# A change to a kernel

A Trainium2 kernel in raw Bass. Each change is traced through the code before it is run; then its result is given, and at the end why.

## The inputs

From the reference program:

~~~python
D_MODEL = 1024
BATCH = 1
SEQ = 256
DEPTH = 2
DEC_BATCH = 8
DEC_SEQ = 4
PAST_LEN = 2048
PAGE_SIZE = 128
N_BRANCH = 4
BRANCH_WIDTH = D_MODEL // N_BRANCH
EPS = 1e-6
GLA_HEADS = 4
GLA_HEAD_K = BRANCH_WIDTH // GLA_HEADS // 2
GLA_HEAD_V = BRANCH_WIDTH // GLA_HEADS
GLA_GATE_RANK = 16
GLA_GATE_TAU = 16.0
GLA_CHUNK = 32
MLA_HEADS = 4
MLA_NOPE_DIM = 64
MLA_ROPE_DIM = 32
MLA_V_DIM = BRANCH_WIDTH // MLA_HEADS
MLA_Q_LORA = 256
MLA_KV_LORA = 128
ROPE_THETA = 10000.0
Q_BLOCK = 128
RWKV_HEADS = 4
RWKV_HEAD = BRANCH_WIDTH // RWKV_HEADS
RWKV_DECAY_LORA = 64
RWKV_A_LORA = 64
RWKV_GATE_LORA = 128
RWKV_LN_EPS = 64e-5
MLSTM_HEADS = 4
MLSTM_HEAD_QK = BRANCH_WIDTH // MLSTM_HEADS
MLSTM_HEAD_V = BRANCH_WIDTH // MLSTM_HEADS
MLSTM_CHUNK = 64
MEM_LEN = 256
CA_HEADS = 4
CA_HEAD_DIM = D_MODEL // CA_HEADS
D_FF = 2816
CONV_W = 3
GLA_SIZES = (GLA_HEADS * GLA_HEAD_K, GLA_HEADS * GLA_HEAD_K, GLA_HEADS * GLA_HEAD_V, GLA_GATE_RANK, GLA_HEADS * GLA_HEAD_V)
~~~

The reference program's inputs, by name, type and shape:

~~~text
x_prompt: float32 [1, 256, 1024]
x_sample: float32 [8, 4, 1024]
mem_prompt: float32 [1, 256, 1024]
cache_ckv: float32 [2, 160, 128, 128]
cache_kpe: float32 [2, 160, 128, 32]
page_table: int32 [8, 16]
cache_mem_k: float32 [2, 8, 256, 4, 256]
cache_mem_v: float32 [2, 8, 256, 4, 256]
state_gla: float32 [2, 8, 4, 32, 64]
state_rwkv: float32 [2, 8, 4, 64, 64]
state_rwkv_shift: float32 [2, 8, 1024]
state_mlstm_c: float32 [2, 8, 4, 64, 64]
state_mlstm_n: float32 [2, 8, 4, 64]
state_mlstm_m: float32 [2, 8, 4]
state_conv: float32 [2, 8, 2, 2816]
norm_pre_mix: float32 [2, 1024]
norm_post_mix: float32 [2, 1024]
norm_pre_ca: float32 [2, 1024]
norm_post_ca: float32 [2, 1024]
norm_pre_ffn: float32 [2, 1024]
norm_post_ffn: float32 [2, 1024]
w_in: float32 [2, 1024, 7352]
gla_w_gate2: float32 [2, 16, 128]
gla_b_gate: float32 [2, 128]
gla_norm: float32 [2, 64]
mla_norm_q: float32 [2, 256]
mla_norm_kv: float32 [2, 128]
mla_w_uq: float32 [2, 256, 384]
mla_w_uk: float32 [2, 4, 128, 64]
mla_w_uv: float32 [2, 4, 128, 64]
rwkv_mu: float32 [2, 1024]
rwkv_w0: float32 [2, 256]
rwkv_w2: float32 [2, 64, 256]
rwkv_a0: float32 [2, 256]
rwkv_a2: float32 [2, 64, 256]
rwkv_g2: float32 [2, 128, 256]
rwkv_k_k: float32 [2, 256]
rwkv_k_a: float32 [2, 256]
rwkv_r_k: float32 [2, 4, 64]
rwkv_ln_w: float32 [2, 256]
rwkv_ln_b: float32 [2, 256]
mlstm_i_bias: float32 [2, 4]
mlstm_f_bias: float32 [2, 4]
mlstm_norm: float32 [2, 256]
w_branch: float32 [2, 4, 256, 1024]
w_out: float32 [2, 1024, 1024]
ca_norm_mem: float32 [2, 1024]
ca_w_q: float32 [2, 1024, 1024]
ca_w_k: float32 [2, 1024, 1024]
ca_w_v: float32 [2, 1024, 1024]
ca_w_o: float32 [2, 1024, 1024]
ffn_w_up: float32 [2, 1024, 5632]
ffn_conv_w: float32 [2, 3, 2816]
ffn_conv_b: float32 [2, 2816]
ffn_w_down: float32 [2, 2816, 1024]
~~~

## The kernel

This version passes the check below. Parts that the changes do not touch are left out, as marked.

~~~python
from contextlib import ExitStack
import numpy as np
import concourse.bass as bass
from concourse import mybir
F32 = mybir.dt.float32
I32 = mybir.dt.int32
ALU = mybir.AluOpType
ACT = mybir.ActivationFunctionType
AX = mybir.AxisListType
P = 128
D = 1024
KD = D // P
L = 2
TP, NB, TS = 256, 8, 4
# ... lines 15 to 20 stand in the diff
KF = FF // P
MEM = 256
CH = 64
NCH = TP // CH
TT = [(0, 128), (128, 128), (256, NS)]
EXT = 1 + TP + NB * (1 + TS)
EXC = 2 + TP + NB * (2 + TS)
NEG = -1e30
DECAY = float(np.exp(-0.5))
SCALE_MLA = 96.0 ** -0.5
SCALE_CA = 256.0 ** -0.5
# ... lines 32 to 46 left out
NMAT = _v
# ... lines 48 to 54 stand in the diff
NCON = _v
SLOT = 16
RING = 5
GEMM_BANKS = 4
def plan():
    tiles, at = [], 0
    def add(stage, index, n, reader, hold=False):
        nonlocal at
        tiles.append((stage, index, at, n, reader))
        if not hold:
            at += n
# ... lines 66 to 88 left out
TILES, NBLOCK = plan()
# ... lines 90 to 98 left out
STAGES = {
# ... lines 100 to 104 left out
                     "post_ffn_done"),
# ... lines 106 to 114 stand in the diff
    "rwkv_tensor": ("rw_lora", "rw_kks", "rw_bonus", "rw_ut", "rw_mean", "rw_ss"),
# ... lines 116 to 120 left out
def program(nc, t_in, t_out):
    with ExitStack() as ctx:
# ... lines 123 to 125 left out
        def S(name):
            name = SERIES.get(name, name)
            if name not in sems:
                sems[name] = ctx.enter_context(nc.semaphore(name))
            return sems[name]
        def at(name, n=1):
            return S(name), n + PLACE.get(name, 0)
# ... lines 133 to 137 left out
        X = sb("x_residual", [P, KD, N])
        H = sb("h_normed", [P, KD, N])
        O = sb("o_branches", [P, KD, N])
        SQ = sb("squares", [P, KD, N])
# ... lines 142 to 148 left out
        ps = ctx.enter_context(nc.psum_tensor("banks", [P, 8, 512], F32))
        def carve(word, *shape):
            n = int(np.prod(shape))
            assert word + n <= WORK, (word, n)
            a = work[:, word:word + n]
            if len(shape) == 2:
                a = a.rearrange("p (a b) -> p a b", a=shape[0])
            elif len(shape) == 3:
                a = a.rearrange("p (a b c) -> p a b c", a=shape[0], b=shape[1])
            return a, word + n
        def C(name, n=None, rows=P, r0=0):
            n = {"ident": P, "ones": P}.get(name, 1) if n is None else n
            return con[r0:r0 + rows, CON[name]:CON[name] + n]
        def V(name, j=0, rows=P):
            return vec[0:rows, VEC[name] + j:VEC[name] + j + 1]
        def M(name, a, b, r0=0, r1=P):
# ... lines 165 to 178 stand in the diff
        g_t3, w0 = carve(w0, N)
        g_cum, w0 = carve(w0, N)
        g_eb, w0 = carve(w0, N)
        g_enb, w0 = carve(w0, N)
        g_ebe, w0 = carve(w0, N)
        g_q, w0 = carve(w0, N)
        g_k, w0 = carve(w0, N)
# ... lines 186 to 219 stand in the diff
        l_ie, w0 = carve(w0, EXT)
        l_me, w0 = carve(w0, EXT)
        l_b, w0 = carve(w0, N)
        l_nm, w0 = carve(w0, N)
        l_g, w0 = carve(w0, N)
        L_WE, L_EM, L_WI, L_SO = 0, N, 2 * N, 2 * N + NS
        l_rows, w0 = carve(w0, 2 * N + NS + NB)
        l_mo, w0 = carve(w0, 1 + NB)
        l_m0, w0 = carve(w0, NB)
        l_gw, w0 = carve(w0, 24)
        l_kw, w0 = carve(w0, 3, 256)
        l_w, w0 = carve(w0, 4, 416)
        l_vb, w0 = carve(w0, 4, NB * 64)
        l_c0, w0 = carve(w0, 2, NB * 64)
        l_n0, w0 = carve(w0, 2, NB)
        l_nbc, w0 = carve(w0, 2, NB, 64)
        l_so, w0 = carve(w0, 2, NB)
        l_qw, w0 = carve(w0, 2, NS)
        l_den, w0 = carve(w0, 2, N)
        l_h, w0 = carve(w0, 2, N)
        l_r, w0 = carve(w0, 2, N)
        l_cp, w0 = carve(w0, 2, 64)
        l_np, w0 = carve(w0, 2)
        r_tw, w0 = carve(0, N)
        r_sg, w0 = carve(w0, N)
        r_s, w0 = carve(w0, 2, N)
        r_a, w0 = carve(w0, 2, N)
        r_g, w0 = carve(w0, 2, N)
        r_kk, w0 = carve(w0, 2, N)
        r_t, w0 = carve(w0, 2, N)
        r_cs, w0 = carve(w0, 2, N)
        r_csx, w0 = carve(w0, 2, N)
        r_cse, w0 = carve(w0, 2, N)
        r_rk, w0 = carve(w0, 2, N)
        r_al, w0 = carve(w0, 2, N)
        r_be, w0 = carve(w0, 2, N)
        r_ka, w0 = carve(w0, 2, N)
        r_rh, w0 = carve(w0, 2, N)
        r_bo, w0 = carve(w0, 2, N)
        r_d = work[:, w0 - 5 * 2 * N:w0 - 5 * 2 * N + 8 * (EXT - 1)].rearrange("p (a b) -> p a b", a=8)
        r_tok, w0 = carve(w0, 4, 256)
        r_at, w0 = carve(w0, 4, P)
        r_tm, w0 = carve(w0, 4, P)
        r_tt, w0 = carve(w0, 4, P)
        r_x, w0 = carve(w0, 4, P)
        r_off, w0 = carve(w0, 4, P)
        r_bt, w0 = carve(w0, 4, P)
        r_rb, w0 = carve(w0, 4, P)
        r_rkm, w0 = carve(w0, 4, P)
        r_bv, w0 = carve(w0, 256)
        r_gt, w0 = carve(w0, 2, P)
        r_u, w0 = carve(w0, 256)
        r_st, w0 = carve(w0, 2, 64)
        r_s0, w0 = carve(w0, 2, NB * 64)
# ... lines 274 to 276 left out
        r_sh, _ = carve(w0, 8, 1 + NB)
# ... lines 278 to 297 stand in the diff
        f_s, w0 = carve(w0, KF, 2 * NB)
        f_o, w0 = carve(w0, KF, 2 * (1 + NB))
        def per_batch(ap, n):
            return ap.rearrange("p (b t) -> p b t", t=n)
        def smp(ap):
            return per_batch(ap[:, TP:N], TS)
# ... lines 304 to 324 left out
        def dma(eng, name, dst, src):
            dq[name] = dq.get(name, 0) + 16
            eng.dma_start(dst, src).then_inc(S(name), 16)
        with nc.Block() as block:
            @block.sync
            def _(sp):
                sp.dma_start(con[:, :], t_in["const"]).then_inc(S("load_once"), 16)
                sp.dma_start(X[:, :, :], t_in["x"]).then_inc(S("load_once"), 16)
                sp.dma_start(pages[:, :], t_in["pages"]).then_inc(S("load_once"), 16)
                sp.wait_ge(*at("load_once", 48))
        with nc.Fori(0, L) as layer:
# ... lines 336 to 345 left out
            with nc.Block() as block:
                @block.sync
                def _(sp):
                    def slot(s):
                        if s >= RING:
                            sp.wait_ge(*at("gemm_done", slot_done(s - RING)))
# ... lines 352 to 376 stand in the diff
                @block.gpsimd
                def _(pool):
                    dma(pool, "load_vec", vec[:, :], dram("vec"))
                    dma(pool, "load_mat", mat[:, :], dram("mat"))
# ... lines 381 to 385 left out
                    pool.wait_ge(*at("mla_norm"))
# ... lines 387 to 403 left out
                    dma(pool, "stores_rw", dram_out("rwkv_s"), r_s0[:, :, :])
                    dma(pool, "stores_rw", dram_out("rwkv_p"), r_st[:, :, :])
                    dma(pool, "stores_rw", dram_out("shift_ps"), r_sh[:, :, :])
# ... lines 407 to 422 stand in the diff
                    dma(pool, "stores_conv", dram_out("conv_ps"), f_o[:, :, :])
                    pool.wait_ge(*at("stores_conv", 16))
                @block.tensor
                def _(pe):
                    mm = nc.tensor.matmul
                    def add(out, lhs, rhs):
                        return mm(out, lhs, rhs, start=False, stop=True, skip_group_check=True)
                    def put(out, lhs, rhs):
                        return mm(out, lhs, rhs, start=True, stop=True, skip_group_check=True)
                    def turn(out, in_):
                        k = in_.shape[0]
                        return nc.tensor.transpose(out, in_, ident[0:k, 0:k])
# ... lines 435 to 442 left out
                    def gemm(g, rhs, lhs=None, width=N):
                        stage, _, first, n, _ = TILES[g]
# ... lines 445 to 532 left out
                    put(ps[:, 3, 0:N], C("ones"), SQ[:, 4, :]).then_inc(S("mla_ss"), 1)
                    pe.wait_ge(*at("mla_norm"))
# ... lines 535 to 541 left out
                    last.then_inc(S("mla_q"), 1)
                    pe.wait_ge(*at("mla_qn"))
# ... lines 544 to 546 left out
                    last.then_inc(S("mla_ql"), 1)
                    pe.wait_ge(*at("mla_qlc"))
                    for qt in range(2):
# ... lines 550 to 563 left out
                        for h in range(4):
                            for b in range(qt + 1):
                                last = mm(ps[:, 6, h * P:(h + 1) * P], m_cktok[:, b, :], m_pt[:, b, h, :],
# ... lines 567 to 593 stand in the diff
                    last.then_inc(S("mla_o"), 1)
                    pe.wait_ge(*at("ml_exp"))
                    pe.wait_ge(*at("mla_done"))
                    for i, (c0, n) in enumerate(TT):
# ... lines 598 to 610 left out
                    for h in range(4):
                        if h >= 2:
                            pe.wait_ge(*at("ml_w", h - 1))
                        bias, qk = ps[:, 4 + h % 2, :], ps[:, 6 + h % 2, :]
# ... lines 615 to 790 left out
                    pe.wait_ge(*at("mixed", KD))
                    sum_squares("mem", MEM)
                    pe.wait_ge(*at("mem_done"))
                    for g, t in tiles_of("mem_k"):
                        gemm(g, lambda k: c_mem[:, k, :], width=MEM)
                    for g, t in tiles_of("mem_v"):
# ... lines 797 to 806 left out
                    for qt in range(2):
# ... lines 808 to 812 left out
                        pe.wait_ge(*at("ca_pn", qt + 1))
# ... lines 814 to 818 left out
                        for h in range(4):
                            for j in range(2):
                                d = 2 * h + j
                                for b in range(2):
# ... lines 823 to 849 stand in the diff
                    sum_squares("pre_ffn")
                    pe.wait_ge(*at("pre_ffn_done"))
                    for g, t in tiles_of("ffn_a", "ffn_g"):
                        gemm(g, lambda k: H[:, k, :])
# ... lines 854 to 858 left out
                def _(act):
                    step = Steps(act, "act_step")
                    A = nc.scalar.activation
                    def copy(out, in_, signal=None):
                        step(A(out, in_, ACT.Copy), signal)
                    def wait(name, n=1):
                        act.wait_ge(*at(name, n))
# ... lines 866 to 902 left out
                    wait("mla_ss")
# ... lines 904 to 906 left out
                    wait("mla_ql")
                    copy(m_ql, ps[:, 0:4, 0:N], "mla_qlc")
                    for qt in range(2):
                        nk = (qt + 1) * P
                        wait("mla_max", qt + 1)
                        for h in range(4):
                            step(A(m_p[:, h, 0:nk], ps[:, h, 0:nk], ACT.Exp, bias=m_nm[:, h:h + 1], scale=SCALE_MLA,
                                   accum_out=m_sum[:, h:h + 1]), "mla_p" if h == 3 else None)
                        wait("mla_pt", qt + 1)
                        for b in range(qt + 1):
                            copy(m_pt[:, b, :, :], ps[:, 4 + b, :].rearrange("p (h t) -> p h t", h=4),
# ... lines 918 to 935 stand in the diff
                    step(A(l_t[0:4, :], l_t[0:4, :], ACT.Exp))
                    step(A(l_t[0:4, :], l_t[0:4, :], ACT.Ln, bias=one[0:4, :]), "ml_log")
                    wait("ml_rows")
                    step(A(l_rows[0:4, :], l_rows[0:4, :], ACT.Exp), "ml_exp")
# ... lines 940 to 1004 left out
                    wait("mixed", KD)
                    squares("mem", c_mem, MEM)
                    rstd("mem", MEM)
                    for g, t in tiles_of("mem_k"):
                        tile_ready(g)
                        copy(c_mkt[:, t[1], :], ps[:, g % GEMM_BANKS, 0:MEM], "bank_read_act")
                    for g, t in tiles_of("mem_v"):
# ... lines 1012 to 1025 left out
                    for qt in range(2):
                        wait("ca_max", qt + 1)
                        for h in range(4):
                            step(A(c_p[:, h, :], ps[:, h, 0:MEM], ACT.Exp, bias=c_nm[:, h:h + 1], scale=SCALE_CA,
                                   accum_out=c_sum[:, h:h + 1]), "ca_p" if h == 3 else None)
                        wait("ca_pt", qt + 1)
                        copy(c_pt, ps[:, 4:6, :].rearrange("p b (h t) -> p b h t", h=4), "ca_ptc")
# ... lines 1033 to 1048 stand in the diff
                    wait("post_ca_done")
                    squares("pre_ffn", X[:, :, :])
# ... lines 1051 to 1069 left out
                def _(dve):
                    step = Steps(dve, "dve_step")
                    v = nc.vector
                    def wait(name, n=1):
                        dve.wait_ge(*at(name, n))
                    def tt(out, a, b, op, signal=None):
                        step(v.tensor_tensor(out, a, b, op), signal)
                    def ts(out, a, s1, s2, op0, op1=None, signal=None):
                        if op1 is None:
                            step(v.tensor_scalar(out, a, s1, None, op0), signal)
                        else:
                            step(v.tensor_scalar(out, a, s1, s2, op0, op1), signal)
                    def stt(out, a, s, b, op0, op1, signal=None):
                        step(v.scalar_tensor_tensor(out, a, s, b, op0, op1), signal)
                    def copy(out, in_, signal=None):
                        step(v.tensor_copy(out, in_), signal)
                    def fill(out, value, signal=None):
                        step(v.memset(out, value), signal)
                    MUL, ADD, SUB, MAX, MIN = ALU.mult, ALU.add, ALU.subtract, ALU.max, ALU.min
# ... lines 1089 to 1148 left out
                    wait("mla_q")
                    copy(m_qn, ps[:, 2:4, 0:N])
                    tt(m_ta, ps[:, 4, 0:N], C("cos", N), MUL)
                    tt(m_tb, ps[:, 5, 0:N], C("sin", N), MUL)
# ... lines 1153 to 1165 stand in the diff
                        step(v.tensor_reduce(m_mx[:, :], ps[:, 0:4, 0:nk], AX.X, MAX))
                        ts(m_nm, m_mx, -SCALE_MLA, None, MUL, signal="mla_max")
                        wait("mla_p", qt + 1)
# ... lines 1169 to 1184 stand in the diff
                    stt(l_t[0:4, :], l_x[0:4, :], -1.0, l_x[0:4, :], MUL, MIN, "ml_abs")
                    fill(l_fe[0:4, :], NEG)
                    fill(l_ie[0:4, :], 0.0)
                    ts(ext_prompt(l_ie[0:4]), PR[0:4, MIX1, 0:TP], V("i_bias", 0, 4), None, ADD)
# ... lines 1189 to 1351 left out
                    for g, t in tiles_of("up"):
# ... lines 1353 to 1357 left out
                        if n:
                            tt(PR[:, d, :], PR[:, d, :], RS[:, :], ADD, "mixed" if n == 3 else None)
                    normed("mem", c_mem, c_mem, MEM)
                    residual("post_mix")
# ... lines 1362 to 1383 stand in the diff
                    for k in range(KF + 1):
# ... lines 1385 to 1396 left out
                        if k >= 1:
# ... lines 1398 to 1401 left out
                            c, src = f_c[:, j % 2, :], ps[:, g % GEMM_BANKS, :]
# ... lines 1403 to 1413 left out
        with nc.Block() as block:
            @block.sync
            def _(sp):
                sp.dma_start(t_out["y"], X[:, :, :]).then_inc(S("store_y"), 16)
                sp.wait_ge(S("store_y"), 16)
# ... lines 1419 to 1424 left out
def constants():
    c = np.zeros((P, NCON), np.float32)
    def put(name, a):
        c[:a.shape[0], CON[name]:CON[name] + a.shape[1]] = a
    i = np.arange(P)
    row, col = i[:, None], i[None, :]
# ... lines 1431 to 1439 left out
    for j in range(6):
# ... lines 1441 to 1443 left out
        if j == 0:
            put("level0", later.T * 1.0)
    put("bias_tok", np.where(col <= row, 0.0, NEG))
    m = np.zeros((P, 416))
# ... lines 1448 to 1455 stand in the diff
        c[h, at:at + 64] = 1
    put("batch", (np.arange(NS)[:, None] // TS == np.arange(NB)[None, :]) * 1.0)
    half = 16
    freq = (np.float32(10000.0) ** (-np.arange(half, dtype=np.float32) / np.float32(half))).astype(np.float32)
    pos = np.concatenate([np.arange(TP), PAGES * PAGE + np.arange(NS) % TS]).astype(np.float32)
    ang = (pos[None, :] * freq[:, None]).astype(np.float32).astype(np.float64)
    put("cos", np.tile(np.cos(ang), (8, 1)))
    put("sin", np.tile(np.concatenate([-np.sin(ang), np.sin(ang)]), (4, 1)))
# ... lines 1464 to 1482 left out
    kr = w[:, o_mla + 384:o_mla + 416]
# ... lines 1484 to 1503 left out
def kernel(**inputs):
# ... lines 1505 to 1522 left out
    for name, src in (("w0", "rwkv_w0"), ("a0", "rwkv_a0"), ("k_k", "rwkv_k_k"), ("k_a", "rwkv_k_a"), ("ln_w", "rwkv_ln_w"),
                      ("ln_b", "rwkv_ln_b"), ("ml_norm", "mlstm_norm"), ("norm_q", "mla_norm_q")):
# ... lines 1525 to 1543 left out
    mat("uk", i["mla_w_uk"].transpose(0, 1, 3, 2).reshape(L, 2, P, P).transpose(0, 2, 1, 3).reshape(L, P, 256))
    mat("uv", i["mla_w_uv"].transpose(0, 2, 1, 3).reshape(L, P, 256))
    mat("wa", i["rwkv_w2"])
    mat("wa", i["rwkv_a2"], 64)
# ... lines 1548 to 1558 stand in the diff
    a["shift"] = np.ascontiguousarray(i["state_rwkv_shift"].reshape(L, NB, 8, P).transpose(0, 3, 2, 1))
    a["ml_c"] = two(i["state_mlstm_c"])
    a["ml_n"] = np.ascontiguousarray(i["state_mlstm_n"].reshape(L, NB, 2, P).transpose(0, 3, 2, 1))
    a["ml_m"] = np.ascontiguousarray(i["state_mlstm_m"].transpose(0, 2, 1))
# ... lines 1563 to 1565 left out
    t_in = {k: nc.dram_tensor("in_" + k, t.shape, mybir.dt.from_np(t.dtype), kind="ExternalInput").ap()
# ... lines 1567 to 1573 left out
    ckv, kpe = tok(o["ckv"]), tok(o["kpe"])
# ... lines 1575 to 1578 left out
    mm = tok(o["ml_m_ps"])
# ... lines 1580 to 1590 left out
~~~

## The check

Each version is built for the chip and then run in the instruction-level simulator with its race detector on. The run must end, and the outputs must be finite and agree with the reference within bounds. A version can fail by a data race, a semaphore race, a deadlock, NaN or inf, wrong values, a read of memory that it has not written, or a refusal by the build. The simulator fills memory that was never written with NaN and refuses most reads of bytes that still belong to an earlier tile. The race detector takes semaphore waits and drains, with what follows from them, as order. Queue order serves between TensorE's matmuls and transposes, except in the row-tile case below; on another engine it does not order a compute instruction's write after an earlier compute instruction's read, whatever the distance. It also counts as data races, when nothing orders them, two engines on one PSUM bank and 32-partition quadrant, reads included; two matmuls from different row tiles of one tiling mode into one bank and quadrant; and two Pool instructions in which different Q7 cores both read or both write the same 16 partitions, the cores being counted from each operand's start partition. A wait on an engine's compute instruction covers its earlier compute instructions. Most reads of SBUF or PSUM bytes last written under another tensor's name are refused, padding included.

## Change 1, to the kernel above

~~~diff
--- before.py
+++ after.py
@@ -15,6 +15,7 @@
 NS = NB * TS
 N = TP + NS
 PAGES, PAGE = 16, 128
+KV_SLOTS = 4
 POOL = NB * PAGES * 5 // 4
 KEYS = PAGES * PAGE
 FF = 2816
@@ -48,7 +49,7 @@
 _v, CON = 0, {}
 for _name, _n in (("ident", 128), ("ones", 128), ("blk64", 128), ("upper", 128), ("strict", 128), ("upper_s", NS),
                   ("strict_s", NS), ("level", 6 * 128), ("level0", 128), ("bias_tok", 128), ("bias_m", 416),
-                  ("bias_own", NB * NS), ("sel_h", 4 * 128), ("sel_p", 2 * 128), ("batch", NB), ("cos", N), ("sin", N),
+                  ("bias_own", NS), ("bias_own_t", 128), ("sel_h", 4 * 128), ("sel_p", 2 * 128), ("batch", NB), ("cos", N), ("sin", N),
                   ("reset", N), ("reset_m", N), ("eps", 1), ("eps_r", 1), ("one", 1), ("kk_b", 1)):
     CON[_name] = _v
     _v += _n
@@ -106,9 +107,10 @@
     "gla_tensor": ("gla_z", "gla_turned", "gla_att", "gla_ds", "gla_o", "gla_ss"),
     "gla_scalar": ("gla_log", "gla_exp", "gla_sq", "gla_r"),
     "gla_vector": ("gla_abs", "gla_cum", "gla_k", "gla_kt", "gla_attm", "gla_state", "gla_done"),
-    "mla_tensor": ("mla_ss", "mla_q", "mla_ql", "mla_o"),
+    "mla_tensor": ("mla_ss", "mla_q", "mla_ql", "mla_own", "mla_o"),
+    "ca_vector": ("ca_sub_s", "ca_pn_s", "ca_pts"),
     "mla_scalar": ("mla_sq", "mla_r", "mla_qlc", "mla_done"),
-    "mla_vector": ("mla_norm", "mla_qn", "mla_qs"),
+    "mla_vector": ("mla_norm", "mla_qn", "mla_qs", "mla_own_max"),
     "mlstm_tensor": ("ml_turned", "ml_num", "ml_mean", "ml_ds", "ml_ss"),
     "mlstm_scalar": ("ml_log", "ml_exp", "ml_sq", "ml_r"),
     "mlstm_vector": ("ml_abs", "ml_rows", "ml_gw", "ml_k", "ml_h", "ml_c", "ml_state", "ml_done"),
@@ -165,14 +167,12 @@
             return mat[r0:r1, MAT[name] + a:MAT[name] + b]
         ident = C("ident")
         eps, eps_r, one = C("eps"), C("eps_r"), C("one")
-        kv, w0 = [], 0
-        for i in range(2):
-            a, w0 = carve(w0, PAGES, 256)
+        kv, kr, w0 = [], [], 0
+        for i in range(KV_SLOTS):
+            a, w0 = carve(w0, PAGES, P)
             kv.append(a)
-        kpe = []
-        for i in range(2):
-            a, w0 = carve(w0, 512)
-            kpe.append(a)
+            a, w0 = carve(w0, PAGES // 4, P)
+            kr.append(a)
         g0 = w0
         g_t1, w0 = carve(g0, N)
         g_t2, w0 = carve(w0, N)
@@ -186,34 +186,38 @@
         g_ke, w0 = carve(w0, N)
         g_ktok, w0 = carve(w0, 3, P)
         g_att, w0 = carve(w0, 3, 512)
-        g_vb, w0 = carve(w0, 4, NB * 64)
+        sqf = SQ[:, :, :].rearrange("p a b -> p (a b)")
+        g_vb = sqf[:, 0:4 * NB * 64].rearrange("p (h n) -> p h n", h=4)
         g_st, w0 = carve(w0, NCH + 1, 64)
         g_ra, w0 = carve(w0, 2, N)
         g_s0, w0 = carve(w0, NB, 64)
         g_s1, _ = carve(g0, NB, 64)
         m_cqn, w0 = carve(g0, 2, N)
+        m_qn, w0 = carve(w0, 2, N)
+        m_rr, w0 = carve(w0, 2, N)
+        m_ta, w0 = carve(w0, N)
+        m_tb, w0 = carve(w0, N)
+        m_kt, _ = carve(g0, 4, 512)
         m_ck, w0 = carve(w0, N)
         m_cktok, w0 = carve(w0, 3, P)
-        m_ta, w0 = carve(w0, N)
-        m_tb, w0 = carve(w0, N)
         m_kp, w0 = carve(w0, N)
-        m_qn, w0 = carve(w0, 2, N)
         m_qp, w0 = carve(w0, N)
         m_ql, w0 = carve(w0, 4, N)
-        m_qls, w0 = carve(w0, NB, 16)
-        m_qps, w0 = carve(w0, NB, 16)
+        m_qls, w0 = carve(w0, P)
+        m_qps, w0 = carve(w0, P)
         m_ol, w0 = carve(w0, 4, N)
         m_mx, w0 = carve(w0, 4)
         m_nm, w0 = carve(w0, 4)
         m_sum, w0 = carve(w0, 4)
         m_rec, w0 = carve(w0, 4)
-        m_diag, w0 = carve(w0, 16)
-        m_pts, w0 = carve(w0, 17 * 16)
-        m_rr, w0 = carve(w0, 2, N)
-        sqf = SQ[:, :, :].rearrange("p a b -> p (a b)")
         m_p = sqf[:, 0:1024].rearrange("p (h s) -> p h s", h=4)
         m_pt = sqf[:, 1024:2048].rearrange("p (b h t) -> p b h t", b=2, h=4)
-        m_ps = sqf[0:16, 0:KEYS + NS]
+        m_ps = [sqf[:, i * 512:(i + 1) * 512].rearrange("p (b g c) -> p b g c", b=2, c=16) for i in range(2)]
+        m_po = sqf[0:NS, 1024:1024 + P]
+        m_cm = sqf[:, 1152:1152 + P]
+        m_dg = sqf[:, 1280:1280 + P]
+        m_rc = sqf[:, 1408:1408 + P]
+        m_m = sqf[:, 1536:1540]
         l_x, w0 = carve(0, N)
         l_t, w0 = carve(w0, N)
         l_fe, w0 = carve(w0, EXT)
@@ -278,20 +282,18 @@
         c_mem, w0 = carve(0, KD, MEM)
         c_mkt, w0 = carve(w0, KD, MEM)
         c_mv, w0 = carve(w0, 2, D)
-        c_k, c_v = [], []
-        for i in range(2):
-            a, w0 = carve(w0, KD, MEM)
-            c_k.append(a)
-            a, w0 = carve(w0, 2, D)
-            c_v.append(a)
-        c_mx, w0 = carve(w0, 4)
+        c_kv = []
+        for i in range(4):
+            a, w0 = carve(w0, 2 * D)
+            c_kv.append(a)
+        c_pts, w0 = carve(w0, NB, 2, 16)
+        c_mx, w0 = carve(w0, 8)
         c_nm, w0 = carve(w0, 4)
-        c_sum, w0 = carve(w0, 4)
-        c_rec, w0 = carve(w0, 4)
+        c_sum, w0 = carve(w0, 8)
+        c_rec, w0 = carve(w0, 8)
         c_p = sqf[:, 0:1024].rearrange("p (h s) -> p h s", h=4)
         c_pt = sqf[:, 1024:2048].rearrange("p (b h t) -> p b h t", b=2, h=4)
-        c_ps = sqf[:, 0:MEM]
-        c_pts = sqf[:, 1024:1280].rearrange("p (b t) -> p b t", b=2)
+        c_ps = sqf[:, 0:NB * MEM].rearrange("p (b s) -> p b s", b=NB)
         f_f, w0 = carve(0, KF, N)
         f_a, w0 = carve(w0, 2, EXC)
         f_c, w0 = carve(w0, 2, EXC - 2)
@@ -352,25 +354,25 @@
                         src = t_in["w"][bass.ds(layer, 1), s].rearrange("o p a -> (o p) a")
                         sp.dma_start(ring[:, s % RING, :], src).then_inc(S(f"slot_full{s % RING}"), 16)
                     def cache(b):
-                        if b >= 2:
-                            sp.wait_ge(*at("mla_ol_s", b - 1))
+                        if b >= KV_SLOTS:
+                            sp.wait_ge(*at("mla_pv", (b - KV_SLOTS) // 2 + 1))
                         for p in range(PAGES):
                             page = sp.value_load(pages[0:1, b * PAGES + p:b * PAGES + p + 1],
                                                  min_val=0, max_val=POOL - 1)
-                            src = t_in["kv"][bass.ds(layer, 1), bass.ds(page, 1)].rearrange("o g p a -> (o g p) a")
-                            sp.dma_start(kv[b % 2][:, p, :], src).then_inc(S(f"kv_full{b % 2}"), 16)
-                            src = t_in["kpe"][bass.ds(layer, 1), bass.ds(page, 1)].rearrange("o g p a -> (o g p) a")
-                            q = p // 4
-                            sp.dma_start(kpe[b % 2][32 * q:32 * q + 32, p % 4 * P:(p % 4 + 1) * P], src)\
-                                .then_inc(S(f"kv_full{b % 2}"), 16)
+                            full = S(f"kv_full{b % KV_SLOTS}")
+                            src = t_in["pool_ckv"][bass.ds(layer, 1), bass.ds(page, 1)].rearrange("o g p a -> (o g p) a")
+                            sp.dma_start(kv[b % KV_SLOTS][:, p, :], src).then_inc(full, 16)
+                            src = t_in["pool_kpe"][bass.ds(layer, 1), bass.ds(page, 1)].rearrange("o g p a -> (o g p) a")
+                            r = slice(32 * (p % 4), 32 * (p % 4) + 32)
+                            sp.dma_start(kr[b % KV_SLOTS][r, p // 4, :], src).then_inc(full, 16)
                     n_in = tiles_of("gate")[0][1][2] // SLOT
                     for s in range(n_in):
                         slot(s)
-                    cache(0)
-                    cache(1)
+                    for b in range(KV_SLOTS):
+                        cache(b)
                     for s in range(n_in, n_in + RING):
                         slot(s)
-                    for b in range(2, NB):
+                    for b in range(KV_SLOTS, NB):
                         cache(b)
                     for s in range(n_in + RING, NSLOT):
                         slot(s)
@@ -407,16 +409,16 @@
                     pool.wait_ge(*at("rw_done"))
                     pool.wait_ge(*at("stores_rw", 48))
                     dma(pool, "load_mem", c_mem[:, :, :], t_in["mem"])
-                    for b in range(NB):
-                        if b >= 2:
-                            pool.wait_ge(*at("ca_o_s", b - 1))
-                        dma(pool, f"ca_k_full{b % 2}", c_k[b % 2][:, :, :], t_in["mem_k"][bass.ds(layer, 1), b].rearrange("o p a b -> (o p) a b"))
-                        dma(pool, f"ca_v_full{b % 2}", c_v[b % 2][:, :, :], t_in["mem_v"][bass.ds(layer, 1), b].rearrange("o (t p) d -> p (o t) d", p=P))
-                        if b == 1:
+                    for i in range(2 * NB):
+                        if i >= 4:
+                            pool.wait_ge(*at("ca_ss_s", i - 3) if i < 4 + NB else at("ca_o_s", i - 3 - NB))
+                        src = t_in["mem_k" if i < NB else "mem_v"][bass.ds(layer, 1), i % NB].rearrange("o p a -> (o p) a")
+                        dma(pool, f"ca_full{i % 4}", c_kv[i % 4][:, :], src)
+                        if i == 3:
                             read_done(pool, "mem_v")
                             dma(pool, "stores_mem", dram_out("mem_kt"), c_mkt[:, :, :])
                             dma(pool, "stores_mem", dram_out("mem_v"), c_mv[:, :, :])
-                    pool.wait_ge(*at("ca_oc", 2 + NB))
+                    pool.wait_ge(*at("ca_oc", 3))
                     pool.wait_ge(*at("stores_mem", 32))
                     dma(pool, "load_conv", f_s[:, :, :], dram("conv"))
                     pool.wait_ge(*at("conv_state", KF))
@@ -567,27 +569,64 @@
                                           start=b == 0, stop=b == qt)
                         last.then_inc(S("mla_ol"), 1)
                     pe.wait_ge(*at("mla_qs"))
-                    for b in range(NB):
-                        pe.wait_ge(*at(f"kv_full{b % 2}", 16 * 2 * PAGES * (b // 2 + 1)))
-                        pe.wait_ge(*at("mla_olc", 2 + b))
-                        for q in range(4):
-                            put(ps[0:16, q, :], m_qls[:, b, :], kv[b % 2][:, 4 * q:4 * q + 4, P:2 * P])
-                            r = slice(32 * q, 32 * q + 32)
-                            add(ps[0:16, q, :], m_qps[r, b, :], kpe[b % 2][r, :])
-                        put(ps[0:16, 4, 0:NS], m_qls[:, b, :], m_ck[:, TP:N])
-                        add(ps[0:16, 4, 0:NS], m_qps[0:32, b, :], m_kp[0:32, TP:N])
-                        add(ps[0:16, 4, 0:NS], ident[0:16, 0:16], C("bias_own", NB * NS, 16)[:, b * NS:(b + 1) * NS])\
-                            .then_inc(S("mla_ss_s"), 1)
-                        pe.wait_ge(*at("mla_d_s", b + 1))
+                    put(ps[:, 7, 0:NS], m_qls, m_ck[:, TP:N])
+                    add(ps[:, 7, 0:NS], m_qps[0:32, :], m_kp[0:32, TP:N])
+                    add(ps[:, 7, 0:NS], ident, C("bias_own", NS))
+                    put(ps[0:NS, 7, P:2 * P], m_ck[:, TP:N], m_qls)
+                    add(ps[0:NS, 7, P:2 * P], m_kp[0:32, TP:N], m_qps[0:32, :])
+                    add(ps[0:NS, 7, P:2 * P], ident[0:NS, 0:NS], C("bias_own_t", P, NS)).then_inc(S("mla_own"), 1)
+                    def page_turns(b, j):
+                        n = 4 * b + j
+                        if j == 0:
+                            pe.wait_ge(*at(f"kv_full{b % KV_SLOTS}", 32 * PAGES * (b // KV_SLOTS + 1)))
+                        if n >= 2:
+                            pe.wait_ge(*at("pages_copied", n - 1))
+                        for i in range(4):
+                            last = turn(ps[:, 4 + n % 2, i * P:(i + 1) * P], kv[b % KV_SLOTS][:, 4 * j + i, :])
+                        last.then_inc(S("pages_turned"), 1)
+                    def page_scores(b, j):
+                        q = m_qls[:, 16 * b:16 * b + 16]
+                        pe.wait_ge(*at("pages_copied", 4 * b + j + 1))
+                        for k in range(4):
+                            c = 64 * b + 16 * j
+                            last = mm(ps[:, k, c:c + 16], m_kt[:, j, k * P:(k + 1) * P], q, start=j == 0, stop=False,
+                                      skip_group_check=True)
+                        last.then_inc(S("page_scores"), 1)
+                        if j == 3:
+                            for k in range(4):
+                                r = slice(32 * k, 32 * k + 32)
+                                for i in range(4):
+                                    c = 64 * b + 16 * i
+                                    last = add(ps[:, k, c:c + 16], kr[b % KV_SLOTS][r, i, :], m_qps[r, 16 * b:16 * b + 16])
+                            last.then_inc(S("mla_ss_s"), 1)
+                    def attend(g):
+                        pe.wait_ge(*at("mla_p_s", g + 1))
+                        pt, c = m_ps[g % 2], slice(32 * g, 32 * g + 32)
                         for p in range(PAGES):
-                            put(ps[:, 5, p * 16:(p + 1) * 16], m_ps[:, p * P:(p + 1) * P], m_diag[0:16, :])
-                        put(ps[0:NS, 5, 256:272], m_ps[:, KEYS:KEYS + NS], m_diag[0:16, :]).then_inc(S("mla_pt_s"), 1)
-                        pe.wait_ge(*at("mla_ptc_s", b + 1))
-                        for p in range(PAGES):
-                            mm(ps[:, 6, 0:16], kv[b % 2][:, p, 0:P], m_pts[:, p * 16:(p + 1) * 16], start=p == 0, stop=False)
-                        mm(ps[:, 6, 0:16], m_cktok[0:NS, 2, :], m_pts[0:NS, 256:272], start=False, stop=True)\
-                            .then_inc(S("mla_ol_s"), 1)
-                    pe.wait_ge(*at("mla_olc", 2 + NB))
+                            mm(ps[:, 6, 256 + 32 * g:256 + 32 * g + 32], C("ones"), pt[:, :, p, :], start=p == 0, stop=False)
+                        mm(ps[:, 6, 256 + 32 * g:256 + 32 * g + 32], C("ones", P, NS), m_po[:, c], start=False, stop=True)
+                        for b in (2 * g, 2 * g + 1):
+                            out = ps[:, 7, 256 + 16 * b:256 + 16 * b + 16]
+                            for p in range(PAGES):
+                                mm(out, kv[b % KV_SLOTS][:, p, :], pt[:, b % 2, p, :], start=p == 0, stop=False)
+                            last = mm(out, m_cktok[0:NS, 2, :], m_po[:, 16 * b:16 * b + 16], start=False, stop=True)
+                        last.then_inc(S("mla_pv"), 1)
+                    for g in range(NB // 2):
+                        for b in (2 * g, 2 * g + 1):
+                            for j in range(4):
+                                page_turns(b, j)
+                                if j:
+                                    page_scores(b, j - 1)
+                            page_scores(b, 3)
+                        if g:
+                            attend(g - 1)
+                        pe.wait_ge(*at("mla_cmax", g + 1))
+                        turn(ps[:, 6, 0:P], m_cm).then_inc(S("mla_cmt"), 1)
+                        pe.wait_ge(*at("mla_diag", g + 1))
+                        r = slice(32 * g, 32 * g + 32)
+                        put(ps[:, 6, P:P + 32], C("ones", P, 32, 32 * g), m_dg[r, r]).then_inc(S("mla_mbc"), 1)
+                    attend(NB // 2 - 1)
+                    pe.wait_ge(*at("mla_ols", NB // 2))
                     for h in range(4):
                         hb = 64 * (h % 2)
                         last = put(ps[hb:hb + 64, h // 2, 0:N], M("uv", h * 64, (h + 1) * 64), m_ol[:, h, :])
@@ -823,27 +862,33 @@
                                     last = mm(ps[:, 6 + d // 4, d % 4 * P:(d % 4 + 1) * P], c_mv[:, b, d * P:(d + 1) * P],
                                               c_pt[:, b, h, :], start=b == 0, stop=b == 1)
                         last.then_inc(S("ca_o"), 1)
+                    pe.wait_ge(*at("ca_oc", 2))
                     for b in range(NB):
-                        pe.wait_ge(*at(f"ca_k_full{b % 2}", 16 * (b // 2 + 1)))
-                        pe.wait_ge(*at("ca_oc", 2 + b))
+                        pe.wait_ge(*at(f"ca_full{b % 4}", 16 * (b // 4 + 1)))
+                        k_t = c_kv[b % 4].rearrange("p (a s) -> p a s", a=KD)
                         for h in range(4):
                             for j in range(2):
-                                last = mm(ps[32 * h:32 * h + 32, 0, 0:MEM], O[:, 2 * h + j, TP:N], c_k[b % 2][:, 2 * h + j, :],
-                                          start=j == 0, stop=j == 1)
+                                last = mm(ps[32 * h:32 * h + 32, b // 2, b % 2 * MEM:(b % 2 + 1) * MEM], O[:, 2 * h + j, TP:N],
+                                          k_t[:, 2 * h + j, :], start=j == 0, stop=j == 1)
                         last.then_inc(S("ca_ss_s"), 1)
-                        pe.wait_ge(*at("ca_pn_s", b + 1))
+                    pe.wait_ge(*at("ca_pn_s"))
+                    for b in range(NB):
                         for s in range(2):
-                            last = turn(ps[:, 1, s * P:(s + 1) * P], c_ps[:, s * P:(s + 1) * P])
-                        last.then_inc(S("ca_pt_s"), 1)
-                        pe.wait_ge(*at("ca_ptc_s", b + 1))
-                        pe.wait_ge(*at(f"ca_v_full{b % 2}", 16 * (b // 2 + 1)))
+                            c = b % 2 * 256 + s * P
+                            last = turn(ps[:, 4 + b // 2, c:c + P], c_ps[:, b, s * P:(s + 1) * P])
+                    last.then_inc(S("ca_pt_s"), 1)
+                    pe.wait_ge(*at("ca_pts"))
+                    for b in range(NB):
+                        i = NB + b
+                        pe.wait_ge(*at(f"ca_full{i % 4}", 16 * (i // 4 + 1)))
+                        v_b = c_kv[i % 4].rearrange("p (s d) -> p s d", s=2)
                         for d in range(8):
-                            h = d // 2
+                            h, c = d // 2, (b * 8 + d) * TS
                             for s in range(2):
-                                last = mm(ps[:, 2, d * TS:(d + 1) * TS], c_v[b % 2][:, s, d * P:(d + 1) * P],
-                                          c_pts[:, s, 32 * h + b * TS:32 * h + (b + 1) * TS], start=s == 0, stop=s == 1)
+                                last = mm(ps[:, 0, c:c + TS], v_b[:, s, d * P:(d + 1) * P], c_pts[:, b, s, h * TS:(h + 1) * TS],
+                                          start=s == 0, stop=s == 1)
                         last.then_inc(S("ca_o_s"), 1)
-                    pe.wait_ge(*at("ca_oc", 2 + NB))
+                    pe.wait_ge(*at("ca_oc", 3))
                     for g, t in tiles_of("ca_o"):
                         gemm(g, lambda k: H[:, k, :])
                     sum_squares("post_ca")
@@ -918,18 +963,18 @@
                                  "mla_ptc" if b == qt else None)
                         wait("mla_ol", qt + 1)
                         copy(m_ol[:, :, qt * P:(qt + 1) * P], ps[:, 6, :].rearrange("p (h t) -> p h t", h=4), "mla_olc")
-                    for b in range(NB):
-                        wait("mla_max_s", b + 1)
-                        step(A(m_ps[:, 0:KEYS], ps[0:16, 0:4, :].rearrange("p a b -> p (a b)"), ACT.Exp,
-                               bias=m_nm[0:16, 0:1], scale=SCALE_MLA, accum_out=m_sum[0:16, 0:1]))
-                        step(A(m_ps[:, KEYS:KEYS + NS], ps[0:16, 4, 0:NS], ACT.Exp, bias=m_nm[0:16, 0:1],
-                               scale=SCALE_MLA, accum_out=m_sum[0:16, 1:2]), "mla_p_s")
-                        wait("mla_pt_s", b + 1)
-                        copy(m_pts[:, 0:256], ps[:, 5, 0:256])
-                        copy(m_pts[0:NS, 256:272], ps[0:NS, 5, 256:272], "mla_ptc_s")
-                        wait("mla_ol_s", b + 1)
-                        j = TP + b * TS
-                        copy(m_ol[:, :, j:j + TS], ps[:, 6, 0:16].rearrange("p (h t) -> p h t", h=4), "mla_olc")
+                    for g in range(NB // 2):
+                        for b in (2 * g, 2 * g + 1):
+                            for j in range(4):
+                                n = 4 * b + j
+                                wait("pages_turned", n + 1)
+                                if b:
+                                    wait("page_scores", n - 3)
+                                copy(m_kt[:, j, :], ps[:, 4 + n % 2, :], "pages_copied")
+                        wait("mla_sub", g + 1)
+                        step(A(m_ps[g % 2], m_ps[g % 2], ACT.Exp, scale=SCALE_MLA))
+                        c = slice(32 * g, 32 * g + 32)
+                        step(A(m_po[:, c], m_po[:, c], ACT.Exp, scale=SCALE_MLA), "mla_p_s")
                     wait("mla_o")
                     copy(O[:, 2:4, :], ps[:, 0:2, 0:N], "mla_done")
                     wait("ml_abs")
@@ -1033,16 +1078,11 @@
                         wait("ca_o", qt + 1)
                         copy(H[:, :, qt * P:(qt + 1) * P].rearrange("p (a d) t -> p a d t", a=2),
                              ps[:, 6:8, :].rearrange("p a (d t) -> p a d t", d=4), "ca_oc")
-                    for b in range(NB):
-                        wait("ca_max_s", b + 1)
-                        step(A(c_ps, ps[:, 0, 0:MEM], ACT.Exp, bias=c_nm[:, 0:1], scale=SCALE_CA,
-                               accum_out=c_sum[:, 0:1]), "ca_p_s")
-                        wait("ca_pt_s", b + 1)
-                        copy(c_pts, ps[:, 1, 0:256].rearrange("p (b t) -> p b t", b=2), "ca_ptc_s")
-                        wait("ca_o_s", b + 1)
-                        j = TP + b * TS
-                        copy(H[:, :, j:j + TS], ps[:, 2, 0:8 * TS].rearrange("p (d t) -> p d t", d=8),
-                             "ca_oc")
+                    wait("ca_sub_s")
+                    step(A(c_ps, c_ps, ACT.Exp, scale=SCALE_CA), "ca_p_s")
+                    wait("ca_o_s", NB)
+                    copy(H[:, :, TP:N].rearrange("p d (b t) -> p d b t", t=TS),
+                         ps[:, 0, 0:NB * 8 * TS].rearrange("p (b d t) -> p d b t", b=NB, d=8), "ca_oc")
                     into("ca_o", O)
                     squares("post_ca", O[:, :, :])
                     rstd("post_ca")
@@ -1153,13 +1193,15 @@
                     tt(m_qp, m_ta, m_tb, ADD)
                     copy(m_cktok[:, 0:2, :], ps[:, 6, 0:2 * P].rearrange("p (a b) -> p a b", a=2))
                     copy(m_cktok[0:NS, 2, :], ps[0:NS, 6, 2 * P:3 * P], "mla_qn")
+                    def by_head(a):
+                        return a.rearrange("p (b h t) -> p b h t", b=NB, h=4)
                     for h in range(4):
-                        copy(m_qps[0:32, :, h * TS:(h + 1) * TS], smp(m_qp)[32 * h:32 * h + 32])
+                        copy(by_head(m_qps)[0:32, :, h, :], smp(m_qp)[32 * h:32 * h + 32])
                     for r in (32, 64, 96):
                         copy(m_qps[r:r + 32], m_qps[0:32])
                     wait("mla_qlc")
                     for h in range(4):
-                        copy(m_qls[:, :, h * TS:(h + 1) * TS], smp(m_ql[:, h, :]), "mla_qs" if h == 3 else None)
+                        copy(by_head(m_qls)[:, :, h, :], smp(m_ql[:, h, :]), "mla_qs" if h == 3 else None)
                     for qt in range(2):
                         nk = (qt + 1) * P
                         wait("mla_s", qt + 1)
@@ -1169,16 +1211,39 @@
                         step(v.reciprocal(m_rec, m_sum))
                         tt(m_p[:, :, 0:nk], m_p[:, :, 0:nk],
                            m_rec.rearrange("p (h o) -> p h o", o=1).broadcast_to([P, 4, nk]), MUL, "mla_pn")
-                    for b in range(NB):
-                        wait("mla_ss_s", b + 1)
-                        step(v.tensor_reduce(m_mx[0:16, 0:1], ps[0:16, 0:4, :].rearrange("p a b -> p (a b)"), AX.X, MAX))
-                        step(v.tensor_reduce(m_mx[0:16, 1:2], ps[0:16, 4, 0:NS], AX.X, MAX))
-                        tt(m_mx[0:16, 2:3], m_mx[0:16, 0:1], m_mx[0:16, 1:2], MAX)
-                        ts(m_nm[0:16, 0:1], m_mx[0:16, 2:3], -SCALE_MLA, None, MUL, signal="mla_max_s")
-                        wait("mla_p_s", b + 1)
-                        tt(m_rec[0:16, 0:1], m_sum[0:16, 0:1], m_sum[0:16, 1:2], ADD)
-                        step(v.reciprocal(m_rec[0:16, 1:2], m_rec[0:16, 0:1]))
-                        ts(m_diag[0:16, :], ident[0:16, 0:16], m_rec[0:16, 1:2], None, MUL, signal="mla_d_s")
+                    wait("mla_own")
+                    fill(m_cm, 0.0)
+                    step(v.tensor_reduce(m_m[:, 0:1], ps[:, 7, 0:NS], AX.X, MAX), "mla_own_max")
+                    def scaled(g):
+                        wait("mla_pv", g + 1)
+                        c = slice(32 * g, 32 * g + 32)
+                        step(v.reciprocal(m_rc[:, c], ps[:, 6, 256 + 32 * g:256 + 32 * g + 32]))
+                        view = lambda x: x.rearrange("p (b h t) -> p h b t", b=2, h=4)
+                        j = TP + 2 * TS * g
+                        tt(m_ol[:, :, j:j + 2 * TS].rearrange("p h (b t) -> p h b t", b=2),
+                           view(ps[:, 7, 256 + 32 * g:256 + 32 * g + 32]), view(m_rc[:, c]), MUL, "mla_ols")
+                    for g in range(NB // 2):
+                        c, r = slice(32 * g, 32 * g + 32), slice(32 * g, 32 * g + 32)
+                        for b in (2 * g, 2 * g + 1):
+                            wait("mla_ss_s", b + 1)
+                            step(v.tensor_reduce(m_cm[:, 16 * b:16 * b + 16],
+                                                 ps[:, 0:4, 64 * b:64 * b + 64].rearrange("p k (j c) -> p c k j", c=16), AX.XY, MAX),
+                                 "mla_cmax" if b % 2 else None)
+                        if g:
+                            scaled(g - 1)
+                        wait("mla_cmt", g + 1)
+                        step(v.tensor_reduce(m_m[r, 1:2], ps[r, 6, 0:P], AX.X, MAX))
+                        tt(m_m[r, 2:3], m_m[r, 1:2], m_m[r, 0:1], MAX)
+                        ts(m_dg[r, r], ident[r, r], m_m[r, 2:3], None, MUL, signal="mla_diag")
+                        wait("mla_mbc", g + 1)
+                        copy(m_rc[:, c], ps[:, 6, P:P + 32])
+                        for b in (2 * g, 2 * g + 1):
+                            bc16 = m_rc[:, 16 * b:16 * b + 16].rearrange("p (o u c) -> p o u c", o=1, u=1)
+                            tt(m_ps[g % 2][:, b % 2, :, :].rearrange("p (j k) c -> p k j c", k=4),
+                               ps[:, 0:4, 64 * b:64 * b + 64].rearrange("p k (j c) -> p k j c", c=16),
+                               bc16.broadcast_to([P, 4, 4, 16]), SUB)
+                        tt(m_po[:, c], ps[0:NS, 7, P + 32 * g:P + 32 * g + 32], m_rc[0:NS, c], SUB, "mla_sub")
+                    scaled(NB // 2 - 1)
                     wait("mla_done")
                     wait("load_ml", 48)
                     ts(l_x[0:4, :], PR[0:4, MIX2, :], V("f_bias", 0, 4), None, ADD)
@@ -1362,22 +1427,29 @@
                     normed("pre_ca", H, X)
                     for qt in range(2):
                         wait("ca_s", qt + 1)
-                        step(v.tensor_reduce(c_mx[:, :], ps[:, 0:4, 0:MEM], AX.X, MAX))
-                        ts(c_nm, c_mx, -SCALE_CA, None, MUL, signal="ca_max")
+                        step(v.tensor_reduce(c_mx[:, 0:4], ps[:, 0:4, 0:MEM], AX.X, MAX))
+                        ts(c_nm, c_mx[:, 0:4], -SCALE_CA, None, MUL, signal="ca_max")
                         wait("ca_p", qt + 1)
-                        step(v.reciprocal(c_rec, c_sum))
-                        tt(c_p, c_p, c_rec.rearrange("p (h o) -> p h o", o=1).broadcast_to([P, 4, MEM]), MUL, "ca_pn")
+                        step(v.reciprocal(c_rec[:, 0:4], c_sum[:, 0:4]))
+                        tt(c_p, c_p, c_rec[:, 0:4].rearrange("p (h o) -> p h o", o=1).broadcast_to([P, 4, MEM]), MUL, "ca_pn")
+                    wait("ca_ss_s", NB)
+                    wait("ca_oc", 2)
+                    sc = ps[:, 0:4, :].rearrange("p k (b s) -> p (k b) s", b=2)
+                    step(v.tensor_reduce(c_mx[:, :], sc, AX.X, MAX))
+                    tt(c_ps, sc, c_mx.rearrange("p (b o) -> p b o", o=1).broadcast_to([P, NB, MEM]), SUB, "ca_sub_s")
+                    wait("ca_p_s")
+                    step(v.tensor_reduce(c_sum[:, :], c_ps, AX.X, ADD))
+                    step(v.reciprocal(c_rec, c_sum))
+                    tt(c_ps, c_ps, c_rec.rearrange("p (b o) -> p b o", o=1).broadcast_to([P, NB, MEM]), MUL, "ca_pn_s")
+                    wait("ca_pt_s")
                     for b in range(NB):
-                        wait("ca_ss_s", b + 1)
-                        step(v.tensor_reduce(c_mx[:, 0:1], ps[:, 0, 0:MEM], AX.X, MAX))
-                        ts(c_nm[:, 0:1], c_mx[:, 0:1], -SCALE_CA, None, MUL, signal="ca_max_s")
-                        wait("ca_p_s", b + 1)
-                        step(v.reciprocal(c_rec[:, 0:1], c_sum[:, 0:1]))
-                        ts(c_ps, c_ps, c_rec[:, 0:1], None, MUL, signal="ca_pn_s")
+                        src = ps[:, 4 + b // 2, b % 2 * 256:(b % 2 + 1) * 256].rearrange("p (s h k) -> p s h k", s=2, h=4)
+                        copy(c_pts[:, b].rearrange("p s (h t) -> p s h t", h=4), src[:, :, :, b * TS:(b + 1) * TS],
+                             "ca_pts" if b == NB - 1 else None)
                     residual("post_ca")
                     normed("pre_ffn", H, X)
                     wait("load_conv", 16)
-                    wait("ca_oc", 2 + NB)
+                    wait("ca_oc", 3)
                     for i in range(2):
                         fill(f_a[:, i, 0:2], 0.0, "conv_halo")
                     g_tiles = tiles_of("ffn_g")
@@ -1448,8 +1520,10 @@
     m[:, 0:128] = m[:, 256:384] = np.where(row <= col, 0.0, NEG)
     m[:NS, 384:416] = np.where(same4 & (r4 <= c4), 0.0, NEG)
     put("bias_m", m)
-    t, b, k = np.arange(16)[:, None, None] % TS, np.arange(NB)[None, :, None], np.arange(NS)[None, None, :]
-    put("bias_own", np.where((k // TS == b) & (k % TS <= t), 0.0, NEG).reshape(16, NB * NS))
+    k = np.arange(NS)[None, :]
+    own = np.where((k // TS == row // 16) & (k % TS <= row % TS), 0.0, NEG)
+    put("bias_own", own)
+    put("bias_own_t", own.T)
     for h in range(4):
         c[h, CON["sel_h"] + h * P:CON["sel_h"] + (h + 1) * P] = 1
         at = CON["sel_p"] + h // 2 * P + h % 2 * 64
@@ -1548,11 +1622,12 @@
     mat("g2", i["rwkv_g2"])
     a["mat"] = m
     ckv, kpe = i["cache_ckv"], i["cache_kpe"]
-    a["kv"] = np.concatenate([ckv, ckv.transpose(0, 1, 3, 2)], -1)
-    a["kpe"] = np.ascontiguousarray(kpe.transpose(0, 1, 3, 2))
+    a["pool_ckv"] = ckv
+    a["pool_kpe"] = np.ascontiguousarray(kpe.transpose(0, 1, 3, 2))
     mk = i["cache_mem_k"].reshape(L, NB, MEM, KD, P)
-    a["mem_k"] = np.ascontiguousarray(mk.transpose(0, 1, 4, 3, 2))
-    a["mem_v"] = np.ascontiguousarray(i["cache_mem_v"].reshape(L, NB, MEM, D))
+    a["mem_k"] = np.ascontiguousarray(mk.transpose(0, 1, 4, 3, 2)).reshape(L, NB, P, 2 * D)
+    mv = i["cache_mem_v"].reshape(L, NB, 2, P, D)
+    a["mem_v"] = np.ascontiguousarray(mv.transpose(0, 1, 3, 2, 4)).reshape(L, NB, P, 2 * D)
     a["gla"] = np.ascontiguousarray(i["state_gla"].reshape(L, NB, P, 64).transpose(0, 2, 1, 3))
     two = lambda t: np.ascontiguousarray(t.reshape(L, NB, 2, P, 64).transpose(0, 3, 2, 1, 4).reshape(L, P, 2, NB * 64))
     a["rwkv"] = two(i["state_rwkv"].transpose(0, 1, 2, 4, 3))
~~~

### Trace

**Step 1. The hunks.**
- Constants: `KV_SLOTS = 4`; `bias_own` shrinks to NS and `bias_own_t` is added.
- Series: `mla_own`, `mla_own_max` and `ca_vector` are added.
- Carving: four `kv`/`kr` slots; `g_vb` moves into SQ; `m_kt` overlays `m_cqn`, `m_qn`, `m_rr` and `m_ta`; `m_ps`, `m_po`, `m_cm`, `m_dg`, `m_rc`, `m_m` lie in SQ; cross-attention gets `c_kv[4]`, `c_pts` and wider statistics.
- Sync queue: pages go to slot `b % 4`, guarded by `mla_pv`. Pool queue: 16 transfers into `c_kv`, guarded by `ca_ss_s` and `ca_o_s`.
- PE: own-token scores in bank 7, page turns in banks 4 and 5, scores in banks 0 to 3, maxima and sums in bank 6, outputs in bank 7; cross-attention sample scores in banks 0 to 3, turns in 4 to 7, output in 0.
- ACT: page copies and one Exp pair per g; one Exp for cross-attention.
- DVE: column maxima, subtraction and scaling per g; batched cross-attention softmax.
- Host: own masks and new layouts of pages and memory.

**Step 2. Space.** A kv/kr pair takes 16·128 + 4·128 = 2560 words, so g0 = 10240, against 9216 before. The GLA part adds 2880 + 384 + 1536 + 320 + 576 + 512 = 6208, ending at 16448; it ended at 9216 + 8256 = 17472 before. The MLA part ends at 10240 + 2304 + 3824 = 16368, below that. The cross-attention part grows by only about 268 words. Space is not the failure.

**Step 3. Page indices.** `page_scores(b, j)` puts page 4j+k into bank k, columns 64b+16j. `kr` holds page p in rows 32(p%4), block p//4; the rope add takes rows 32k, block i, into bank k, column 64b+16i, which is page 4i+k. They agree. For b = 0, j = 0 `start` clears each bank's bits; j = 1, 2, 3 find their columns clear and overwrite; the rope adds accumulate. The clear for b = 1 comes after the adds for b = 0 on the same queue, so no sum is lost.

**Step 4. Row tiles.** Could 32-row matmuls from different row tiles meet in one bank? In `page_scores`, rope row tile k writes only bank k. In bank 6 the `mla_mbc` product uses row tile g, and `attend` uses row tile 0 for `m_po`. For g = 1, `mla_diag` 2 comes from DVE after `scaled(0)`, which waited on `mla_pv` 1, so `attend(0)` has finished. `attend(1)` waits on `mla_p_s` 2, which follows `mla_mbc` 2. These are ordered.

**Step 5. Page pipeline, ACT against PE.** n = 0 and 1 turn into banks 4 and 5; n = 2 waits for `pages_copied` 1. ACT at n = 4 waits for `page_scores` 1 before overwriting `m_kt[:, 0]`. At n = 31 it waits for 28. The overlay is also covered: PE passed `mla_qs` and its earlier reads of `m_qn` before the first turn, and ACT waits on that turn.

**Step 6. Slots and deadlock.** `cache(4)` waits for `mla_pv` 1, raised in `attend(0)` at the end of g = 1, which needs only samples 0 to 3. `cache(7)` waits for 2, raised at the end of g = 2, where b = 4 and 5 are needed. No cycle appears.

**Step 7. Banks 0 to 3 between two samples of one g.** Who holds PE back while DVE reads b = 0? DVE does `wait("mla_ss_s", b + 1)` and then reduces `ps[:, 0:4, 64 * b:64 * b + 64]`, all 128 partitions of banks 0 to 3. PE, after raising `mla_ss_s` to 1, goes on to `page_turns(1, 0)` (waits: `kv_full1`, `pages_copied` 3), `page_turns(1, 1)` (`pages_copied` 4), and `page_scores(1, 0)`, which waits for `pages_copied` 5 and writes columns 64 to 79 of banks 0 to 3.

`pages_copied` 5 comes from ACT at n = 4, whose waits are `pages_turned` 5 and `page_scores` 1. Neither depends on DVE. `mla_cmax` is raised only for odd b, and PE waits on it after both samples. The removed `mla_d_s` wait was the one that held PE behind DVE's readings of a sample.

So DVE's read for b = 0 and PE's write for b = 1 are unordered in the same banks and quadrants. Disjoint columns do not help: the Trainium skill's PSUM page says a TensorE write and a VectorE read of one bank and quadrant collide even at different addresses. The same holds for b = 2 against 3, and 4 against 5, up to 6 against 7.

**Step 8. Does the step between two g have the same gap?** `page_scores(2, 0)` waits for `pages_copied` 9, which ACT gives only after `wait("mla_sub", 1)`. DVE's subtractions from banks 0 to 3 precede that signal. Closed there, but that wait does not reach inside a g, where step 7 stands.

**Step 9. Bank 6 in g = 1.** PE runs `attend(0)`, raises `mla_pv` to 1, waits for `mla_cmax` 2 and then transposes into `ps[:, 6, 0:P]`. DVE signals `mla_cmax` 2 before calling `scaled(0)`, which reads `ps[:, 6, 256:288]` with `reciprocal`. PE waits on `mla_ols` only after the last `attend`. The transpose and the reciprocal are therefore a second unordered pair on one bank, met later.

**Step 10. Own scores and SQ.** DVE's `own_max` read of bank 7 precedes `mla_sub`, which precedes `mla_p_s` 1 and the first bank 7 output, so it is ordered. `m_cm` over the old `m_pt` is written after `mla_own`, hence after PE's reads. Earlier readers of bank 7 stand in omitted lines.

**Step 11. Cross-attention.** All eight sample scores finish (`ca_ss_s` 8) before DVE reads banks 0 to 3. PE waits for `ca_pn_s` before turning into banks 4 to 7, and for `ca_pts` before writing bank 0. `c_ps` overwrites the `c_pt` range after `wait("ca_oc", 2)`. Slot i ≥ 4 waits on `ca_ss_s` i−3, and from i = 12 on `ca_o_s` i−11, the right readers. No fault is visible.

**Step 12. Weighing.** Indices, space and slot counts hold up. Step 7 is missing order on every schedule, since no chain from the b = 0 reduction leads to PE's b = 1 writes; step 9 adds another. The expected first failure is a PSUM bank conflict between DVE's `m_cm` reduction and PE's `page_scores` of the next sample, reported as a data race.

Verdict before the run: it fails with a data race (chance of passing: 5 in 100).

### Result

The version failed with a data race.

~~~text
PsumBankConflict: PSUM bank conflict (core 0): PE WRITE(banks) and the earlier DVE READ(banks) both use PSUM bank 0, partitions 0-31, and nothing orders them: the earlier instruction is DVE instruction #70 and engine PE is only synchronized with DVE instructions through #67.
Prior Instruction I-8435 : DVE TensorReduce wait:S[mla_ss_s]>=1 out=[dt.float32@squares_set+1152:[[2304, 128], [1, 16]]] in=[dt.float32@banks_set:[[4096, 128], [1, 16], [512, 4], [16, 4]]] op=AluOpType.max axis=AxisListType.XY  update:S[dve_step]++1
Current Instruction I-4232 :  PE Matmult wait:S[pages_copied]>=5 out=[dt.float32@banks_set+64:[[4096, 128], [1, 16]]] in=[dt.float32@work_set+14960:[[17500, 128], [1, 16]], dt.float32@work_set+10240:[[17500, 128], [1, 128]]] start_tensor_calc=True stop_tensor_calc=False tile_size=(128, 128) tile_position=(0, 0) 
~~~

## Trying a fix

Step 7 found it. PE's write at `banks_set+64` is `page_scores(1, 0)`, released by `pages_copied` 5; DVE #70 is the `m_cm` reduction after `mla_ss_s` 1, while PE is synchronized only through #67. Step 9's bank 6 pair, `turn` against `scaled(g - 1)`, is the same slip and needs `mla_ols`.

~~~diff
--- before.py
+++ after.py
@@ -588,4 +588,6 @@
                         q = m_qls[:, 16 * b:16 * b + 16]
                         pe.wait_ge(*at("pages_copied", 4 * b + j + 1))
+                        if j == 0 and b % 2:
+                            pe.wait_ge(*at("mla_cmax", b))
                         for k in range(4):
                             c = 64 * b + 16 * j
@@ -621,5 +623,7 @@
                         if g:
                             attend(g - 1)
-                        pe.wait_ge(*at("mla_cmax", g + 1))
+                        if g:
+                            pe.wait_ge(*at("mla_ols", g))
+                        pe.wait_ge(*at("mla_cmax", 2 * g + 2))
                         turn(ps[:, 6, 0:P], m_cm).then_inc(S("mla_cmt"), 1)
                         pe.wait_ge(*at("mla_diag", g + 1))
@@ -1229,5 +1233,5 @@
                             step(v.tensor_reduce(m_cm[:, 16 * b:16 * b + 16],
                                                  ps[:, 0:4, 64 * b:64 * b + 64].rearrange("p k (j c) -> p c k j", c=16), AX.XY, MAX),
-                                 "mla_cmax" if b % 2 else None)
+                                 "mla_cmax")
                         if g:
                             scaled(g - 1)
~~~

`mla_cmax` now counts samples, so `page_scores(b, 0)` for odd b follows the reduction of b - 1, and 2g + 2 still means both reductions. `mla_ols` g puts `scaled(g - 1)` before the transpose in bank 6. No cycle appears: DVE needs `mla_pv` g, which `attend(g - 1)` raises before PE waits. Space is unchanged. The remaining risk is a fault that the first one hid in left-out lines or in cross-attention, which the failed run never reached. Chance of passing: 80 in 100.

The patched version passed the check.

The run confirms that the patched version has no such conflict in the simulator; it was not run on a chip. The patch cures the fault: PE now waits for DVE's own read in both places. It gives up the overlap of an odd sample's first scores with the even sample's reduction, and of the bank 6 transpose with `scaled(g - 1)`. The `mla_ols` hunk was not tested alone, so its need rests on the code. The printed lines show no further place to mend.

## Why change 1 failed

The rule that decides the case comes from the message and from the PSUM page of the Trainium skill: two engines on one bank and quadrant need an order between them, even at disjoint columns.

A run on the chip can go wrong when the two overlap: that page gives a `PSUM_COLLISION` error and wrong read data. Not run on a chip.

In the kernel before the change, PE's `mla_d_s` and `mla_olc` waits followed DVE's reductions.

The trace in hindsight. Step 7 decided it and names the exact pair; its waits 3, 4 and 5 recount correctly.

Step 1 is false in "overlays `m_cqn`, `m_qn`, `m_rr` and `m_ta`": those hold 2016 words, `m_kt` 2048, so it also covers 32 words of `m_tb`. DVE has finished with them before `mla_qs`. Step 7's "the one that held PE" is false: `mla_olc` followed DVE's maximum too.

Step 9's second fault stands in the printed code, but no run showed it. The patched version closes it with a wait for `mla_ols` before the transpose. The message's `work_set+14960` confirms step 2's layout. Step 10 left earlier bank 7 readers to omitted lines.

To carry over. When a per-item softmax is batched and the wait that followed each item's PSUM read is removed, trace from the reader to the next writer of those banks; semaphores from a third engine order nothing against that reader unless that engine had waited on it, directly or through others, before it signalled, and disjoint columns of a bank do not help.
